# A change to a kernel

A Trainium2 kernel in raw Bass. Each change is traced through the code before it is run; then its result is given, and at the end why.

## The inputs

From the reference program:

~~~python
D_MODEL = 1024
BATCH = 1
SEQ = 256
DEPTH = 2
HEAD_DIM = 64
FOX_HEADS = 4
SB_HEADS = 4
MLA_HEADS = 4
MLA_Q_RANK = 256
MLA_KV_RANK = 128
MLA_NOPE_DIM = 64
MLA_ROPE_DIM = 32
MLA_V_DIM = 128
ROPE_THETA = 10000.0
BLOCK_Q = 128
FOX_W = FOX_HEADS * HEAD_DIM
SB_W = SB_HEADS * HEAD_DIM
MLA_W = MLA_HEADS * MLA_V_DIM
MIX_W = FOX_W + SB_W + MLA_W
IN_SPLITS = (FOX_W, FOX_W, FOX_W, FOX_HEADS, SB_W, SB_W, SB_W, MLA_Q_RANK, MLA_KV_RANK, MLA_ROPE_DIM)
IN_W = sum(IN_SPLITS)
PEER_HEADS = 8
PEER_NKEYS = 128
PEER_EXPERTS = PEER_NKEYS * PEER_NKEYS
PEER_QDIM = 128
PEER_TOPK = 16
TOKEN_CHUNK = 128
PLE_DIM = 256
EPS = 1e-6
kernel_name = "hymba_fox_stickbreak_mla_peer_trunk"
_drawn_inputs = setup_inputs
def setup_inputs(seed: int = 0) -> dict:
    key = jax.random.key(seed)
    ks = jax.random.split(key, 24)
    f32 = jnp.float32
    def normal(k, shape, scale):
        return jax.random.normal(k, shape, f32) * scale
    def gain(k, shape):
        return 1.0 + 0.02 * jax.random.normal(k, shape, f32)
    return {
        "x": normal(ks[0], (BATCH, SEQ, D_MODEL), 1.0),
        "p": normal(ks[1], (DEPTH, BATCH, SEQ, PLE_DIM), 1.0),
        "positions": jnp.broadcast_to(jnp.arange(SEQ, dtype=jnp.int32), (BATCH, SEQ)),
        "norm_mix_g": gain(ks[2], (DEPTH, D_MODEL)),
        "w_in": normal(ks[3], (DEPTH, D_MODEL, IN_W), D_MODEL ** -0.5),
        "b_forget": jax.random.uniform(ks[4], (DEPTH, FOX_HEADS), f32, 1.0, 5.0),
        "mla_q_norm_g": gain(ks[5], (DEPTH, MLA_Q_RANK)),
        "w_uq": normal(ks[6], (DEPTH, MLA_Q_RANK, MLA_HEADS * (MLA_NOPE_DIM + MLA_ROPE_DIM)), MLA_Q_RANK ** -0.5),
        "mla_kv_norm_g": gain(ks[7], (DEPTH, MLA_KV_RANK)),
        "w_ukv": normal(ks[8], (DEPTH, MLA_KV_RANK, MLA_HEADS * (MLA_NOPE_DIM + MLA_V_DIM)), MLA_KV_RANK ** -0.5),
        "mix_out_norm_g": gain(ks[9], (DEPTH, MIX_W)),
        "w_o": normal(ks[10], (DEPTH, MIX_W, D_MODEL), MIX_W ** -0.5),
        "norm_ffn_g": gain(ks[11], (DEPTH, D_MODEL)),
        "peer_w_query": normal(ks[12], (DEPTH, D_MODEL, PEER_HEADS * PEER_QDIM), D_MODEL ** -0.5),
        "peer_sub_keys": normal(ks[13], (DEPTH, PEER_HEADS, 2, PEER_NKEYS, PEER_QDIM // 2), (PEER_QDIM // 2) ** -0.5),
        "peer_u": normal(ks[14], (DEPTH, PEER_EXPERTS, D_MODEL), D_MODEL ** -0.5),
        "peer_v": normal(ks[15], (DEPTH, PEER_EXPERTS, D_MODEL), PEER_HEADS ** -0.5),
        "w_ple": normal(ks[16], (DEPTH, PLE_DIM, D_MODEL), PLE_DIM ** -0.5),
        "ple_norm_g": gain(ks[17], (DEPTH, D_MODEL)),
        "w_ple_gate": normal(ks[18], (DEPTH, D_MODEL, D_MODEL), D_MODEL ** -0.5),
        "final_norm_g": gain(ks[19], (D_MODEL,)),
    }
def setup_inputs(seed=0):
    import zlib
    import numpy as np
    out = dict(_drawn_inputs(seed))
    spreads = {}
    factors = {'mla_q_norm_g': 2.987, 'ple_norm_g': 24.427, 'final_norm_g': 8.086}
    for name, (base, spread) in spreads.items():
        noise = np.random.default_rng([zlib.crc32(name.encode()), seed]).standard_normal(out[name].shape)
        drawn = base * np.exp(spread * noise) if base else spread * noise
        out[name] = __import__('jax').numpy.asarray(drawn.astype(out[name].dtype))
    for name, factor in factors.items():
        out[name] = (out[name] * factor).astype(out[name].dtype)
    return out
~~~

## The kernel

This version passes the check below. Parts that the changes do not touch are left out, as marked.

~~~python
from contextlib import ExitStack
import numpy as np
import concourse.bass as bass
from concourse import mybir
ALU = mybir.AluOpType
ACT = mybir.ActivationFunctionType
AX_X = mybir.AxisListType.X
F32 = mybir.dt.float32
I32 = mybir.dt.int32
U32 = mybir.dt.uint32
P = 128
D = 1024
KT = D // P
SEQ, TILES, DEPTH = 256, 2, 2
STEPS = DEPTH * TILES
HEADS, HD = 4, 64
NOPE, ROPE, VD = 64, 32, 128
QK = NOPE + ROPE
QR, KVR = 256, 128
FOX_SCALE, MLA_SCALE = HD ** -0.5, QK ** -0.5
IN_W = 3 * 256 + 4 + 3 * 256 + QR + KVR + ROPE
EPS = 1e-6
PH, NKEY, TOPK = 8, 128, 16
EXPERTS = NKEY * NKEY
# ... lines 25 to 55 stand in the diff
SLAB = 2.4
FRONT = [5] + [SLAB] * KT
# ... lines 58 to 99 left out
        turn = Shares(stream, w)
# ... lines 101 to 123 left out
def trunk(nc, x, p_t, pos, gains, forget_b, ffn_g, final_g, w_in, w_latent, w_out, w_query, keys,
          rows, w_ple, w_gate, consts, out):
    with ExitStack() as ctx:
        def sb(name, shape, dt=F32):
            return ctx.enter_context(nc.sbuf_tensor(name, shape, dt))
        def sem(name):
            return ctx.enter_context(nc.semaphore(name))
# ... lines 131 to 137 stand in the diff
        wa = sb("wa", [P, 2048])
        wb = sb("wb", [P, 2048])
        cst = sb("cst", [P, C_W])
        gn = sb("gn", [P, DEPTH, G_W])
# ... lines 142 to 174 stand in the diff
        ssq = sb("ssq", [P, 3])
# ... lines 176 to 187 stand in the diff
        table_spare = sb("table_spare", [P, 1])
        pre = sb("pre", [P, RING])
# ... lines 190 to 192 left out
        acc = ctx.enter_context(nc.psum_tensor("acc", [P, 2, 512], F32))
        bank = [ctx.enter_context(nc.psum_tensor(f"bank{i}", [P, 512], F32)) for i in range(6)]
# ... lines 195 to 202 stand in the diff
        block_id = cst[:, C_BLOCK:C_BLOCK + HALF_P]
        fox_s = wa[:, 0:1024].rearrange("p (h k) -> p h k", h=HEADS)
        probsT = wa[:, 1024:2048].rearrange("p (t c) -> p t c", t=2)
        soft = wa[:, 0:1024].rearrange("p (t c) -> p t c", t=2)
        logb = wb[:, 0:1024].rearrange("p (t c) -> p t c", t=2)
# ... lines 208 to 213 stand in the diff
            return slice(r * HALF_P, (r + 1) * HALF_P)
        def cols_of(c):
            return slice(c * HALF_D, (c + 1) * HALF_D)
        def score(hp):
            hd, half = divmod(hp, 2)
            return bank[4 * half + hd // 4][:, hd % 4 * P:hd % 4 * P + P]
# ... lines 220 to 229 stand in the diff
        dotted = sem("dotted")
        gelued = sem("gelued")
# ... lines 232 to 235 left out
        ids_ready = sem("ids_ready")
# ... lines 237 to 242 left out
        normed = sem("normed")
# ... lines 244 to 247 left out
        cum_copied = sem("cum_copied")
# ... lines 249 to 259 left out
        latT_ready = sem("latT_ready")
# ... lines 261 to 288 left out
        stored = sem("stored")
# ... lines 290 to 294 left out
        order = weight_order()
        block = ctx.enter_context(nc.Block())
        def wait_products(eng, kind, s, last=KT):
            eng.wait_ge(weight_used, 1 + max(n for n, (a, k, b) in enumerate(order) if (a, b) == (kind, s) and k <= last))
# ... lines 299 to 302 left out
            def next_of(s, n=1):
                seen[s.name] = seen.get(s.name, 0) + n
                eng.wait_ge(s, seen[s.name])
            return next_of
        @block.sync
        def _(sp):
            def load(dst, src, s):
                sp.dma_start(dst, src).then_inc(s, 16)
# ... lines 311 to 319 left out
            source = {
# ... lines 321 to 323 left out
                "query": lambda l, k: w_query[l, 2 * k * P:2 * (k + 1) * P, :].rearrange("(a p) n -> p a n", p=P),
                "gate": lambda l, k: w_gate[l, 2 * k * P:2 * (k + 1) * P, :].rearrange("(a p) n -> p a n", p=P),
# ... lines 326 to 347 stand in the diff
                else:
                    dst = wring[:, n % WRING, 0:src.shape[1]]
# ... lines 350 to 363 stand in the diff
            for n in range(STEPS * PAIRS):
                w, k = divmod(n, PAIRS)
                if k % CHUNK_PAIRS == 0:
                    pool.wait_ge(ids_ready, n // CHUNK_PAIRS + 1)
# ... lines 368 to 376 left out
        def _(pe):
            next_of = waiter(pe)
            used = [0]
            def weights(ahead_by=0):
                n = used[0] + ahead_by
                pe.wait_ge(weight_in[n % WRING], 16 * (n // WRING + 1))
                return wring[:, n % WRING, :]
            def release(last):
                used[0] += 1
                last.then_inc(weight_used, 1)
# ... lines 387 to 408 left out
            def turn_rows(src):
                for half in range(2):
                    turn_half(src, half)
# ... lines 412 to 425 left out
            def head_scores(s, qT, kT, width, fox):
                l, t = layer_tile(s)
                for kt in range(t + 1):
                    for hd in range(HEADS):
                        o = bank[kt][:, hd * P:(hd + 1) * P]
# ... lines 431 to 437 stand in the diff
                last.then_inc(scored, 1)
            def turn_probs(s, src):
                l, t = layer_tile(s)
# ... lines 441 to 445 left out
            def weigh(s, dst, src, v, width):
                l, t = layer_tile(s)
                for hd in range(HEADS):
                    for kt in range(t + 1):
                        last = pe.matmul(dst[:, hd * width:(hd + 1) * width], src[:, kt, hd * P:(hd + 1) * P],
                                         v(kt, hd), start=(kt == 0), stop=(kt == t))
                last.then_inc(attended, 1)
            def front(s, turn):
# ... lines 454 to 460 stand in the diff
                        next_of(hT_ready)
                    if s == 0:
# ... lines 463 to 474 left out
            def ahead():
                n = ahead_turn[0]
# ... lines 477 to 483 stand in the diff
                    next_of(hT_ready, 2)
                for k in range(*first):
# ... lines 486 to 492 left out
            def leave(s, turn):
                l, t = layer_tile(s)
                cum, turned_lat = leave_banks(s)
# ... lines 496 to 510 left out
            def turn_group(g):
                next_of(group_in)
                for k in (2 * g, 2 * g + 1):
# ... lines 514 to 520 stand in the diff
                    for a in range(2):
# ... lines 522 to 543 stand in the diff
                next_of(rotated_ready)
                next_of(latent_copied, 4)
                for b, src in ((4, qf), (5, kf)):
# ... lines 547 to 611 left out
                for k in range(KT // 2):
# ... lines 613 to 617 left out
                    for half in range(2):
                        for a in range(2):
                            for hd in range(half * PH // 2, (half + 1) * PH // 2):
                                last = pe.matmul(bank[2 + half][:, hd % 4 * P:hd % 4 * P + P],
                                                 w[:, a * D + hd * P:a * D + (hd + 1) * P], hT[:, 2 * k + a, :],
                                                 start=(k == 0 and a == 0 and hd % 4 == 0),
                                                 stop=(k == KT // 2 - 1 and a == 1), skip_group_check=True)
# ... lines 625 to 659 stand in the diff
                    pe.wait_ge(acc_read, COPIES * s + COPIES // 2 * (half + 1))
                    turn_half(h[:, t, :], half)
                turn()
                def gate(c, k, w):
# ... lines 664 to 668 left out
                if s < STEPS - 1:
                    for k in range(KT // 2):
                        if k % (KT // 4) == 0:
                            next_of(hT_ready)
                        kept = l == DEPTH - 1 and k >= KEPT
# ... lines 674 to 696 left out
        def _(act):
            next_of = waiter(act)
            def experts(step, k):
# ... lines 700 to 707 left out
                act.activation(diag[:, j, :], block_id, ACT.Copy, scale=act_w[:, j:j + 1]).then_inc(diag_ready, 1)
            class GatedStream(Stream):
                def __call__(self, step, a, b):
                    if b > a:
                        act.wait_ge(gate_ready, CHUNKS + step if step else -(-b // CHUNK_PAIRS))
                    Stream.__call__(self, step, a, b)
            def exps(s, src, slot, scale):
                l, t = layer_tile(s)
                next_of(peak_ready)
                for hd in range(HEADS):
                    act.activation(src[:, hd, 0:(t + 1) * P], src[:, hd, 0:(t + 1) * P], ACT.Exp,
                                   bias=peak[:, slot, hd:hd + 1], scale=scale,
                                   accum_out=den[:, slot, hd:hd + 1]).then_inc(probs_ready, 1)
            def copy_probsT(s):
                l, t = layer_tile(s)
                next_of(probs_turned)
                for kt in range(t + 1):
                    act.activation(probsT[:, kt, :], bank[2 + kt][:, :], ACT.Copy).then_inc(probsT_ready, 1)
            def copy_heads(s):
                l, t = layer_tile(s)
                here = slice(t * P, (t + 1) * P)
                for b, qT, kT in zip(front_banks(s), (qTf, qTs), (kTf, kTs)):
                    q2 = b[:, 0:256].rearrange("p (g c) -> p g c", g=2)
                    pairs = qT[:].rearrange("p (g two) c -> p g two c", two=2)
                    for half in range(2):
                        r = slice(half * HD, (half + 1) * HD)
                        act.activation(pairs[r, :, half, :], q2[r, :, :], ACT.Copy).then_inc(heads_ready, 1)
                    act.activation(kT[:, :, here], b[:, 256:512].rearrange("p (g c) -> p g c", g=2),
                                   ACT.Copy).then_inc(heads_ready, 1)
            ahead_turn = [0]
            def ahead():
                n = ahead_turn[0]
                ahead_turn[0] += 1
                if n == 1:
                    act.wait_ge(angles_ready, 2)
                    act.activation(sin[:], ang[:], ACT.Sin).then_inc(trig_ready, 1)
                    act.activation(cos[:], turns_n[:], ACT.Sin).then_inc(trig_ready, 1)
# ... lines 745 to 750 left out
            def leave(s, turn):
# ... lines 752 to 767 left out
                for dst, b in zip((vf, vs), front_banks(s)[2:]):
                    act.activation(dst[:, t, :], b[:, 0:256], ACT.Copy).then_inc(heads_ready, 1)
                turn()
                turn()
            def rest(s, turn):
# ... lines 773 to 779 stand in the diff
                    kv = bank[3 + c][:, 0:384].rearrange("p (h c) -> p h c", h=2)
                    act.activation(kf[:, 2 * c:2 * c + 2, 0:NOPE], kv[:, :, 0:NOPE], ACT.Copy, scale=r).then_inc(latent_copied, 1)
                    act.activation(vm[:, t, 2 * c:2 * c + 2, :], kv[:, :, NOPE:NOPE + VD], ACT.Copy,
# ... lines 783 to 787 left out
                for kt in range(t + 1):
                    act.activation(lom[:, kt, :], bank[kt][:, :], ACT.Abs, scale=FOX_SCALE).then_inc(act_done, 1)
# ... lines 790 to 797 left out
                act.activation(qTm[0:QK, :, :], bank[4][0:QK, :].rearrange("p (h c) -> p h c", h=HEADS),
                               ACT.Copy).then_inc(full_ready, 1)
                act.activation(kTm[0:QK, :, here], bank[5][0:QK, :].rearrange("p (h c) -> p h c", h=HEADS),
                               ACT.Copy).then_inc(full_ready, 1)
# ... lines 802 to 815 left out
                for c in range(2):
                    next_of(query_half)
                    act.activation(queryT[:, 4 * c:4 * c + 4, :], bank[2 + c][:, :].rearrange("p (h c) -> p h c", h=4),
                                   ACT.Copy).then_inc(query_ready, 1)
                turn()
            def choose(s, c, turn):
# ... lines 822 to 825 left out
                if hs:
                    act.activation(best_v[:, hs], best_v[:, hs], ACT.Exp,
# ... lines 828 to 833 stand in the diff
                    next_of(act_done)
            def embed(s, turn):
                for _ in EMBED:
                    turn()
                act.activation(table_spare[:], ident[:, 0:1], ACT.Sigmoid).then_inc(act_done, 1)
                next_of(act_done)
                next_of(ple_r)
                for c in range(2):
                    if c == 0 or s >= STEPS - 2:
                        next_of(gate_half)
                    else:
                        wait_products(act, "gate", s)
                    act.activation(gate_s[:, c * 512:(c + 1) * 512], bank[2 + c][:, :], ACT.Sigmoid,
                                   scale=inv[:, 1, 0:1]).then_inc(sig_ready, 1)
# ... lines 848 to 850 left out
        def _(dve):
            next_of = waiter(dve)
            def link(ins):
                ins.then_inc(dve_done, 1)
                next_of(dve_done)
            def experts(step, k):
# ... lines 857 to 860 left out
                dve.tensor_tensor_reduce(out=u, in0=u, in1=xc[:, step % 2, :], scale=1.0, scalar=0.0,
                                         op0=ALU.mult, op1=ALU.add, accum_out=pre[:, j:j + 1]).then_inc(dotted, 1)
# ... lines 863 to 876 left out
            def squares(src, i, junk):
# ... lines 878 to 886 stand in the diff
                    src = bank[c][:, :].rearrange("p (k c) -> p k c", k=4)
                    if gain is None:
                        ins = dve.tensor_copy(hT[:, 4 * c:4 * c + 4, :], src)
# ... lines 890 to 893 left out
            def peaks(s, dst, slot, scale, fox):
                l, t = layer_tile(s)
                next_of(scored)
# ... lines 897 to 909 stand in the diff
                dve.tensor_scalar(peak[:, slot, :], peak[:, slot, :], -scale, None, ALU.mult).then_inc(peak_ready, 1)
            def copy_group(g, l):
# ... lines 912 to 914 left out
                dve.tensor_tensor(hT[:, k:k + 2, :], bank[5][:, k * P:(k + 2) * P].rearrange("p (k c) -> p k c", k=2),
                                  gain, ALU.mult).then_inc(group_hT, 1)
            def normalised(dst, src, slot, width):
                next_of(probs_ready, HEADS)
                link(dve.reciprocal(den[:, slot, :], den[:, slot, :]))
                dve.tensor_tensor(dst, src.rearrange("p (h c) -> p h c", h=HEADS),
                                  den[:, slot, :].unsqueeze(2).broadcast_to([P, HEADS, width]),
                                  ALU.mult).then_inc(group_in, 1)
            def angles():
# ... lines 924 to 930 left out
                for bits in (6, 14, 22, None):
                    part = float(np.float32(rest)) if bits is None else float(np.floor(rest * 2.0 ** (bits - 0)) / 2.0 ** (bits - 0))
# ... lines 933 to 942 left out
                dve.tensor_scalar(n2, n2, -1.0, float(np.pi / 2), ALU.mult, ALU.add).then_inc(angles_ready, 1)
# ... lines 944 to 968 left out
            def leave(s, turn):
# ... lines 970 to 982 left out
                dve.tensor_copy(lat[:, QR:], b4[:, 260:388]).then_inc(normed, 1)
                dve.tensor_copy(rot[:, HEADS, :], b4[:, 388:420]).then_inc(latents_left, 1)
# ... lines 985 to 990 left out
                dve.tensor_tensor(latT[:], leave_banks(s)[1][:, 0:384].rearrange("p (k c) -> p k c", k=3),
                                  gn[:, l, G_Q:G_Q + 3].unsqueeze(2).broadcast_to([P, 3, P]),
                                  ALU.mult).then_inc(latT_ready, 1)
                turn()
# ... lines 995 to 1010 stand in the diff
                link(dve.tensor_scalar(qf[:, :, 0:NOPE], q3[:, :, 0:NOPE], r, None, ALU.mult))
# ... lines 1012 to 1021 left out
                dve.tensor_copy(kf[:, :, NOPE:QK],
                                rotated[:, HEADS:HEADS + 1, :].broadcast_to([P, HEADS, ROPE])).then_inc(rotated_ready, 1)
# ... lines 1024 to 1037 left out
                dve.tensor_tensor(lom3, lom3, strict4, ALU.mult).then_inc(lom_ready, 1)
# ... lines 1039 to 1055 left out
                dve.tensor_copy(y[:, 256:512], bank[4][:, 256:512]).then_inc(group_in, 1)
# ... lines 1057 to 1063 left out
                dve.tensor_tensor(y[:, 512:1024].rearrange("p (h c) -> p h c", h=HEADS),
                                  bank[5][:, :].rearrange("p (h c) -> p h c", h=HEADS),
                                  den[:, 1, :].unsqueeze(2).broadcast_to([P, HEADS, VD]), ALU.mult).then_inc(normed, 1)
                turn()
                turn()
                if s == 0:
                    next_of(turned)
                    dve.tensor_tensor(hT[:, KT // 2:, :], bank[2][:, :].rearrange("p (k c) -> p k c", k=4),
                                      gn[:, l, G_OUT + KT // 2:G_OUT + KT].unsqueeze(2).broadcast_to([P, 4, P]),
                                      ALU.mult).then_inc(hT_ready, 1)
                else:
                    copy_hT(gn[:, l, G_OUT:G_OUT + KT])
# ... lines 1076 to 1082 stand in the diff
                if t == 0:
                    next_of(row_gain_in, 16)
                xs = xc[:, s % 2, :]
                for i, (banks, slab) in enumerate(out_banks(s)):
# ... lines 1087 to 1096 stand in the diff
                        if i == 2:
                            dve.tensor_tensor(xs[:, c * 512:(c + 1) * 512], part, row_gain[:, c * 512:(c + 1) * 512],
# ... lines 1099 to 1105 stand in the diff
                for _ in range(KT // 2 + 1):
                    turn()
# ... lines 1108 to 1123 left out
                link(ins)
            def choose(s, c, turn):
# ... lines 1126 to 1135 stand in the diff
                link(dve.tensor_copy(top_f[:, halves], top_i[:, halves]))
                pairs = wa[:, h0 * 256:(h0 + n) * 256].rearrange("p (h a b) -> p h a b", h=n, a=TOPK)
# ... lines 1138 to 1168 left out
                cols = slice(h0 * TOPK, (h0 + n) * TOPK)
                dve.tensor_scalar(ids[:, s % 2, cols], a, float(l * EXPERTS), None, ALU.add).then_inc(ids_ready, 1)
                hs = gate_heads(s, c)
                if hs:
# ... lines 1173 to 1176 left out
                    dve.tensor_tensor(gate[:, s % 2].rearrange("p (h k) -> p h k", k=TOPK)[:, hs], best_v[:, hs],
                                      gsum[:, 1, hs].unsqueeze(2).broadcast_to([P, n, TOPK]),
                                      ALU.mult).then_inc(gate_ready, 1)
# ... lines 1180 to 1187 left out
                dve.wait_ge(acc_read, COPIES * w)
            def embed(s, turn):
# ... lines 1190 to 1196 stand in the diff
                for c in range(2):
# ... lines 1198 to 1204 stand in the diff
                        next_of(lift_read)
# ... lines 1206 to 1212 stand in the diff
                if t == 0:
# ... lines 1214 to 1220 stand in the diff
def constants():
    c = np.zeros((P, C_W), np.float32)
    i = np.arange(P)
# ... lines 1224 to 1235 stand in the diff
    return c
def kernel(x, p, positions, norm_mix_g, w_in, b_forget, mla_q_norm_g, w_uq, mla_kv_norm_g, w_ukv,
# ... lines 1238 to 1275 left out
~~~

## The check

Each version is built for the chip and then run in the instruction-level simulator with its race detector on. The run must end, and the outputs must be finite and agree with the reference within bounds. A version can fail by a data race, a semaphore race, a deadlock, NaN or inf, wrong values, a read of memory that it has not written, or a refusal by the build. The simulator fills memory that was never written with NaN and refuses most reads of bytes that still belong to an earlier tile. The race detector takes semaphore waits and drains, with what follows from them, as order. Queue order serves between TensorE's matmuls and transposes, except in the row-tile case below; on another engine it does not order a compute instruction's write after an earlier compute instruction's read, whatever the distance. It also counts as data races, when nothing orders them, two engines on one PSUM bank and 32-partition quadrant, reads included; two matmuls from different row tiles of one tiling mode into one bank and quadrant; and two Pool instructions in which different Q7 cores both read or both write the same 16 partitions, the cores being counted from each operand's start partition. A wait on an engine's compute instruction covers its earlier compute instructions. Most reads of SBUF or PSUM bytes last written under another tensor's name are refused, padding included.

## Change 1, to the kernel above

~~~diff
--- before.py
+++ after.py
@@ -25,31 +25,30 @@
 PAIRS = PH * TOPK
 RING = 8
 WRING, WSLOT = 3, 2048
-HELD = KT // 2
+HELD = KT // 2 + 1
 KEPT = WRING
+OUT_HELD = KT // 2 - 1
 NEG = -1e30
 HALF = ROPE // 2
-C_ID, C_LE, C_GT, C_ONE, C_CAUSAL, C_STRICT, C_SEL, C_FREQ, C_IOTA = 0, 128, 256, 384, 512, 640, 768, 1280, 1296
-C_LATER, C_BLOCK = 1312, 1440
-C_W = 1504
+C_ID, C_LE, C_GT, C_STRICT, C_LATER, C_BLOCK, C_FREQ, C_IOTA, C_ONE = 0, 128, 256, 384, 512, 640, 704, 720, 736
+C_W = 737
 HALF_P, HALF_D = P // 2, D // 2
 TILES_PE = [(0, 0), (1, 1), (1, 0), (0, 1)]
 COPIES = len(TILES_PE)
 G_MIX, G_Q, G_KV, G_OUT, G_PLE, G_W = 0, 8, 10, 11, 19, 27
 IN_LOADS = [("in", k) for k in range(KT)]
-REST_LOADS = [("latent", 0)] + [("out", k) for k in range(KT // 2)] + \
-             [("keys", 0)]
-EMBED_LOADS = [("ple", 0)] + [("gate", k) for k in range(KT // 2)]
+REST_LOADS = [("out", k) for k in range(OUT_HELD)]
+EMBED_LOADS = [("gate", k) for k in range(KT // 2)]
 CHUNKS, CHUNK_HEADS = 4, PH // 4
 CHUNK_PAIRS = CHUNK_HEADS * TOPK
 def layer_tile(s):
     return s // TILES, s % TILES
 def weight_order():
-    order = [(kind, k, 0) for kind, k in REST_LOADS]
+    order = [(kind, k, 0) for kind, k in REST_LOADS] + [("ple", 0, 0)]
     for w in range(STEPS):
         if w >= 1:
             order += [(kind, k, w - 1) for kind, k in EMBED_LOADS
-                      if w < STEPS - 1 or kind == "gate" and k < KEPT]
+                      if w < STEPS - 1 or k < KEPT]
         if w + 1 < STEPS:
             order += [(kind, k, w + 1) for kind, k in (IN_LOADS if w >= 1 else []) + REST_LOADS]
     return order
@@ -131,7 +130,6 @@
         ring = sb("ring", [P, RING, 2 * D])
         wring = sb("wring", [P, WRING, WSLOT])
         h = sb("h", [P, TILES, D])
-        rows_n = sb("rows_n", [P, D])
         hT = sb("hT", [P, KT, P])
         y = sb("y", [P, D])
         xc = sb("xc", [P, 2, D])
@@ -142,33 +140,25 @@
         fb = sb("fb", [P, DEPTH, HEADS])
         row_gain = sb("row_gain", [P, D])
         held = sb("held", [P, HELD, WSLOT])
-        pT = sb("pT", [P, DEPTH * 2, SEQ])
+        held_latent = sb("held_latent", [P, 6 * 256])
+        held_keys = sb("held_keys", [P, PH * NKEY])
+        lifts = sb("lifts", [P, TILES, D])
         posi = sb("posi", [P, TILES], I32)
         posf = sb("posf", [P, TILES])
         ang = sb("ang", [P, TILES, HALF])
         turns_n = sb("turns_n", [P, TILES, HALF])
-        sin = sb("sin", [P, TILES, HALF])
-        cos = sb("cos", [P, TILES, HALF])
         qTf = sb("qTf", [P, HEADS, P])
         kTf = sb("kTf", [P, 2, SEQ])
         qTs = sb("qTs", [P, HEADS, P])
         kTs = sb("kTs", [P, 2, SEQ])
         vf = sb("vf", [P, TILES, 256])
         vs = sb("vs", [P, TILES, 256])
-        qTm = sb("qTm", [P, HEADS, P])
         kTm = sb("kTm", [P, HEADS, SEQ])
         vm = sb("vm", [P, TILES, HEADS, VD])
         zf = sb("zf", [P, 3, HEADS])
         logf = sb("logf", [P, TILES, HEADS])
         F8 = sb("F8", [P, HEADS])
         FT = sb("FT", [P, SEQ])
-        lat = sb("lat", [P, QR + KVR])
-        latT = sb("latT", [P, 3, P])
-        qf = sb("qf", [P, HEADS, QK])
-        kf = sb("kf", [P, HEADS, QK])
-        rot = sb("rot", [P, HEADS + 1, ROPE])
-        rot_p = sb("rot_p", [P, 4, HEADS + 1, HALF])
-        rotated = sb("rotated", [P, HEADS + 1, ROPE])
         peak = sb("peak", [P, 2, HEADS])
         den = sb("den", [P, 2, HEADS])
         ffn_r = sb("ffn_r", [P, 2])
@@ -176,12 +166,7 @@
         inv = sb("inv", [P, 4, 3])
         top_v = sb("top_v", [P, 2 * PH, TOPK])
         top_i = sb("top_i", [P, 2 * PH, TOPK], U32)
-        top_f = sb("top_f", [P, 2 * PH, TOPK])
         best_v = sb("best_v", [P, PH, TOPK])
-        best_i = sb("best_i", [P, PH, TOPK], U32)
-        part_i = sb("part_i", [P, 2, PH, TOPK], U32)
-        part_f = sb("part_f", [P, 2, PH, TOPK])
-        part_id = sb("part_id", [P, 2, PH, TOPK])
         gsum = sb("gsum", [P, 2, PH])
         gate = sb("gate", [P, 2, PAIRS])
         ids = sb("ids", [P, 2, PAIRS], I32)
@@ -195,8 +180,7 @@
         ident = cst[:, C_ID:C_ID + P]
         tri_le = cst[:, C_LE:C_LE + P]
         tri_gt = cst[:, C_GT:C_GT + P]
-        ones = cst[:, C_ONE:C_ONE + P]
-        causal = cst[:, C_CAUSAL:C_CAUSAL + P]
+        ones = cst[:, C_ONE:C_ONE + 1].broadcast_to([P, P])
         strict = cst[:, C_STRICT:C_STRICT + P]
         not_later = cst[:, C_LATER:C_LATER + P]
         iota = cst[:, C_IOTA:C_IOTA + TOPK]
@@ -208,6 +192,20 @@
         lom = wb[:, 1024:2048].rearrange("p (t c) -> p t c", t=2)
         mla_s = wb[:, 1024:2048].rearrange("p (h k) -> p h k", h=HEADS)
         gate_s = wb[:, 0:1024]
+        lat = wa[:, 512:512 + QR + KVR]
+        latT = wa[:, 0:3 * P].rearrange("p (k c) -> p k c", k=3)
+        rot = wb[:, 0:(HEADS + 1) * ROPE].rearrange("p (h c) -> p h c", h=HEADS + 1)
+        rot_p = wa[:, 1024:1024 + 4 * (HEADS + 1) * HALF].rearrange("p (i h c) -> p i h c", i=4, h=HEADS + 1)
+        rotated = wa[:, 1600:1600 + (HEADS + 1) * ROPE].rearrange("p (h c) -> p h c", h=HEADS + 1)
+        qf = wb[:, 1024:1024 + HEADS * QK].rearrange("p (h c) -> p h c", h=HEADS)
+        kf = wb[:, 1408:1408 + HEADS * QK].rearrange("p (h c) -> p h c", h=HEADS)
+        qTm = y[:, 512:1024].rearrange("p (h c) -> p h c", h=HEADS)
+        sin, cos = ang, turns_n
+        top_f = top_i[:].bitcast(F32)
+        part_f, part_id = (y[:, i * 256:(i + 1) * 256].rearrange("p (two h k) -> p two h k", two=2, h=PH) for i in range(2))
+        part_i = part_f.bitcast(U32)
+        best_i = part_i[:, 1]
+        pT = (lifts[:, 1, 0:2 * SEQ].rearrange("p (a s) -> p a s", a=2), kTf[:])
         hT_next = xc[:, 1, :].rearrange("p (k c) -> p k c", k=KT)
         queryT = y[:, :].rearrange("p (h c) -> p h c", h=PH)
         def rows_of(r):
@@ -220,10 +218,15 @@
         x_in = [sem(f"x_in{t}") for t in range(TILES)]
         consts_in = sem("consts_in")
         small_in = sem("small_in")
-        late_in = sem("late_in")
+        pT_in = [sem(f"pT_in{l}") for l in range(DEPTH)]
+        held_latent_in = sem("held_latent_in")
+        held_keys_in = sem("held_keys_in")
         row_gain_in = sem("row_gain_in")
         held_in = [sem(f"held_in{i}") for i in range(HELD)]
         lift_read = sem("lift_read")
+        lift_made = sem("lift_made")
+        lift_copied = sem("lift_copied")
+        latent_done = sem("latent_done")
         weight_in = [sem(f"weight_in{i}") for i in range(WRING)]
         weight_used = sem("weight_used")
         row_in = [sem(f"row_in{i}") for i in range(RING)]
@@ -326,22 +329,38 @@
                 "ple": lambda l, k: w_ple[l].rearrange("(a p) n -> p a n", p=P),
                 "keys": lambda l, k: keys[l],
             }
+            def slab(i):
+                return held[:, i, :].rearrange("p (a n) -> p a n", a=2)
+            def load_p(l):
+                load(pT[l], p_t[l * 2 * P:(l + 1) * 2 * P, :].rearrange("(a p) s -> p a s", p=P), pT_in[l])
             for n, (kind, k, s) in enumerate(order):
                 if n >= WRING:
                     sp.wait_ge(weight_used, n - WRING + 1)
                 l, t = layer_tile(s)
-                if (kind, k, t) == ("keys", 0, 0):
-                    if l:
-                        sp.wait_ge(ids_ready, CHUNKS * TILES * l)
-                    for i in range(HELD):
-                        load(held[:, i, :].rearrange("p (a n) -> p a n", a=2), source["query"](l, i), held_in[i])
-                if (kind, k, s) == ("in", 2, TILES):
+                if n == 0:
+                    load(held_latent[:], source["latent"](0, 0), held_latent_in)
+                if n == WRING:
+                    load(slab(HELD - 1), source["out"](0, OUT_HELD), held_in[HELD - 1])
+                    for i in range(HELD - 1):
+                        load(slab(i), source["query"](0, i), held_in[i])
+                    load(held_keys[:], source["keys"](0, 0), held_keys_in)
+                    load_p(0)
+                if (kind, k, s) == ("in", 0, TILES):
                     sp.wait_ge(ids_ready, CHUNKS * TILES)
+                    load(held_latent[:], source["latent"](1, 0), held_latent_in)
+                if (kind, s) == ("in", TILES) and 1 <= k <= HELD - 1:
+                    load(slab(k - 1), source["query"](1, k - 1), held_in[k - 1])
+                if (kind, k, s) == ("in", 5, TILES):
+                    load(slab(HELD - 1), source["out"](1, OUT_HELD), held_in[HELD - 1])
+                if (kind, k, s) == ("in", 6, TILES):
+                    load(held_keys[:], source["keys"](1, 0), held_keys_in)
+                if (kind, k, s) == ("in", 7, TILES):
                     load(row_gain[:], ffn_g[1].partition_broadcast(P), row_gain_in)
                 if (kind, k, s) == ("gate", 2, STEPS - 2):
                     sp.wait_ge(query_ready, 2 * STEPS)
-                    load(held[:, 0, :].rearrange("p (a n) -> p a n", a=2), source["ple"](l, 0), held_in[0])
-                    load(held[:, 1, :].rearrange("p (a n) -> p a n", a=2), source["gate"](l, KEPT), held_in[1])
+                    load_p(1)
+                    load(slab(0), source["ple"](l, 0), held_in[0])
+                    load(slab(1), source["gate"](l, KEPT), held_in[1])
                 src = source[kind](l, k)
                 if len(src.shape) == 3:
                     dst = wring[:, n % WRING, :].rearrange("p (a n) -> p a n", a=2)
@@ -350,14 +369,13 @@
                 sp.dma_start(dst, src).then_inc(weight_in[n % WRING], 16)
                 if n == WRING - 1:
                     load(row_gain[:], ffn_g[0].partition_broadcast(P), row_gain_in)
-                    load(pT[:], p_t.rearrange("(a p) s -> p a s", p=P), late_in)
             sp.wait_ge(ids_ready, CHUNKS * STEPS)
             load(row_gain[:], final_g.partition_broadcast(P), row_gain_in)
             for t in range(TILES):
                 for c in range(2):
                     sp.wait_ge(result_ready, 2 * t + c + 1)
                     cols = slice(c * 512, (c + 1) * 512)
-                    sp.dma_start(out[t * P:(t + 1) * P, cols], (y, rows_n)[t][:, cols]).then_inc(stored, 16)
+                    sp.dma_start(out[t * P:(t + 1) * P, cols], (y, wa[:, D:])[t][:, cols]).then_inc(stored, 16)
             sp.wait_ge(stored, 16 * 2 * TILES)
         @block.gpsimd
         def _(pool):
@@ -431,7 +449,7 @@
                         keys_at = slice(kt * P, (kt + 1) * P)
                         if fox:
                             pe.matmul(o, qT[:, hd, :], kT[:, hd // 2, keys_at], start=True, stop=False)
-                            last = pe.matmul(o, cst[:, C_SEL + hd * P:C_SEL + (hd + 1) * P], FT[:, keys_at],
+                            last = pe.matmul(o, ident[:, hd:hd + 1].broadcast_to([P, P]), FT[:, keys_at],
                                              start=False, stop=True)
                         else:
                             last = pe.matmul(o, qT[0:width, hd, :], kT[0:width, hd, keys_at], start=True, stop=True)
@@ -454,7 +472,7 @@
                 if s == 0:
                     pe.wait_ge(consts_in, 32)
                 next_of(normed)
-                turn_rows(rows_n)
+                turn_rows(y)
                 turn()
                 for k in range(KT):
                     if k % (KT // 2) == 0:
@@ -477,7 +495,7 @@
                 ahead_turn[0] += 1
                 if n == 3:
                     next_of(normed)
-                    turn_rows(rows_n)
+                    turn_rows(y)
                 first = {10: (0, 2), 12: (2, 3), 14: (3, 5), 16: (5, 8)}.get(n, (0, 0))
                 second = {35: (0, 8)}.get(n, (0, 0))
                 if n == 10:
@@ -514,7 +532,11 @@
                     last = pe.transpose(bank[5][:, k * P:(k + 1) * P], y[:, k * P:(k + 1) * P], ident)
                 last.then_inc(group_turned, 1)
             def project_out(s, k):
-                w = weights()
+                l, t = layer_tile(s)
+                kept = k == OUT_HELD
+                if kept and t == 0:
+                    next_of(held_in[HELD - 1], 16)
+                w = held[:, HELD - 1, :] if kept else weights()
                 g = min(k, 2)
                 first, stop = k <= 2, k != 2
                 for c in range(2):
@@ -522,22 +544,27 @@
                         last = pe.matmul(out_banks(s)[g][0][c][:, :], hT[:, 2 * k + a, :],
                                          w[:, a * D + c * 512:a * D + c * 512 + 512],
                                          start=(first and a == 0), stop=(stop and a == 1), skip_group_check=True)
-                    if c == 0 and k == KT // 2 - 1:
+                    if kept:
                         last.then_inc(out_half, 1)
-                release(last)
+                if not kept:
+                    release(last)
             def rest(s, turn):
                 l, t = layer_tile(s)
-                next_of(latT_ready)
-                next_of(cum_copied)
-                if s != 1:
+                if s == 1:
+                    next_of(lift_copied, 2)
+                else:
+                    next_of(latT_ready)
+                    next_of(cum_copied)
                     next_of(heads_ready, 8)
-                w = weights()
+                if t == 0:
+                    next_of(held_latent_in, 16)
+                w = held_latent
                 for k in range(2):
                     pe.matmul(bank[2][:, 0:384], latT[:, k, :], w[:, k * 384:(k + 1) * 384], start=(k == 0), stop=(k == 1))
                 for c in range(2):
                     last = pe.matmul(bank[3 + c][:, 0:384], latT[:, 2, :], w[:, 768 + c * 384:768 + (c + 1) * 384],
                                      start=True, stop=True)
-                release(last)
+                last.then_inc(latent_done, 1)
                 turn()
                 head_scores(s, qTf, kTf, HD, True)
                 turn()
@@ -625,35 +652,45 @@
                         if k == KT // 2 - 1:
                             last.then_inc(query_half, 1)
                     turn()
-                w = weights()
+                if t == 0:
+                    next_of(held_keys_in, 16)
+                w = held_keys
                 for hp in range(2 * PH):
                     if hp % PH == 0:
                         next_of(query_ready)
                     b = hp % 2 * 64
                     last = pe.matmul(score(hp), queryT[b:b + 64, hp // 2, :], w[b:b + 64, hp // 2 * P:(hp // 2 + 1) * P],
                                      start=True, stop=True)
-                    if hp == PH - 1:
+                    if hp % PH == PH - 1:
                         last.then_inc(keys_half, 1)
-                release(last)
-                turn()
+                turn()
+            def products(l, t, w, b):
+                for c in range(2):
+                    for k in range(2):
+                        last = pe.matmul(b[c][:, :], pT[l][:, k, t * P:(t + 1) * P],
+                                         w[:, k * D + c * 512:k * D + c * 512 + 512], start=(k == 0), stop=(k == 1))
+                return last
             def choose(s, c, turn):
+                if (s, c) == (0, 1):
+                    next_of(latT_ready)
+                    next_of(cum_copied)
+                    pe.wait_ge(pT_in[0], 16)
+                    products(0, 0, weights(), bank[2:4]).then_inc(lift_made, 1)
+                elif (s, c) == (0, 3):
+                    next_of(lift_copied, 2)
+                    release(products(0, 1, weights(), bank[2:4]))
                 for _ in CHOOSE:
                     turn()
             def lift(s):
                 l, t = layer_tile(s)
-                if s == 0:
-                    pe.wait_ge(late_in, 16)
+                if l == 0:
+                    return
                 if s == STEPS - 2:
                     next_of(held_in[0], 16)
+                    pe.wait_ge(pT_in[1], 16)
                 if s == STEPS - 1:
                     pe.wait_ge(lift_read, 2)
-                w = weights() if l < DEPTH - 1 else held[:, 0, :]
-                for c in range(2):
-                    for k in range(2):
-                        last = pe.matmul(bank[4 + c][:, :], pT[:, 2 * l + k, t * P:(t + 1) * P],
-                                         w[:, k * D + c * 512:k * D + c * 512 + 512], start=(k == 0), stop=(k == 1))
-                if l < DEPTH - 1:
-                    release(last)
+                products(l, t, held[:, 0, :], bank[4:6])
             def embed(s, turn):
                 l, t = layer_tile(s)
                 for half in range(2):
@@ -773,7 +810,9 @@
                 l, t = layer_tile(s)
                 here = slice(t * P, (t + 1) * P)
                 turn()
-                wait_products(act, "latent", s)
+                act.wait_ge(latent_done, s + 1)
+                if s == 1:
+                    act.wait_ge(ids_ready, CHUNKS)
                 next_of(latent_r)
                 r = inv[:, 1, 1:2]
                 for c in range(2):
@@ -828,6 +867,14 @@
                                    scale=ffn_r[:, s % 2:s % 2 + 1]).then_inc(gate_exp, 1)
                 for _ in CHOOSE[4:]:
                     turn()
+                if (s, c) in ((0, 1), (0, 3)):
+                    if c == 1:
+                        next_of(lift_made)
+                    else:
+                        wait_products(act, "ple", 0)
+                    for half in range(2):
+                        act.activation(lifts[:, c // 2, half * 512:(half + 1) * 512], bank[2 + half][:, :],
+                                       ACT.Copy).then_inc(lift_copied, 1)
             def begin(w):
                 if w == 0:
                     act.activation(table_spare[:], ident[:, 0:1], ACT.Gelu).then_inc(act_done, 1)
@@ -878,9 +925,9 @@
                 link(dve.tensor_tensor_reduce(out=junk, in0=src, in1=src, scale=1.0, scalar=0.0,
                                               op0=ALU.mult, op1=ALU.add, accum_out=ssq[:, i:i + 1]))
             def norm_rows(src):
-                squares(src, 0, rows_n[:, :])
+                squares(src, 0, y[:, :])
                 rsqrt([D])
-                dve.tensor_scalar(rows_n[:, :], src, inv[:, 1, 0:1], None, ALU.mult).then_inc(normed, 1)
+                dve.tensor_scalar(y[:, :], src, inv[:, 1, 0:1], None, ALU.mult).then_inc(normed, 1)
             def copy_hT(gain, hT=hT):
                 for c in range(2):
                     next_of(turned)
@@ -897,13 +944,13 @@
                 for kt in range(t + 1):
                     src = bank[kt][:, :].rearrange("p (h k) -> p h k", h=HEADS)
                     o = dst[:, :, kt * P:(kt + 1) * P]
-                    mask = causal.unsqueeze(1).broadcast_to([P, HEADS, P])
+                    later = strict.unsqueeze(1).broadcast_to([P, HEADS, P])
                     if fox:
                         link(dve.tensor_tensor(o, src, F8[:, :].unsqueeze(2).broadcast_to([P, HEADS, P]), ALU.add))
                         if kt == t:
-                            link(dve.tensor_tensor(o, o, mask, ALU.add))
+                            link(dve.scalar_tensor_tensor(out=o, in0=later, scalar=NEG, in1=o, op0=ALU.mult, op1=ALU.add))
                     elif kt == t:
-                        link(dve.tensor_tensor(o, src, mask, ALU.add))
+                        link(dve.scalar_tensor_tensor(out=o, in0=later, scalar=NEG, in1=src, op0=ALU.mult, op1=ALU.add))
                     else:
                         link(dve.tensor_copy(o, src))
                 link(dve.tensor_reduce(peak[:, slot, :], dst[:, :, 0:(t + 1) * P], AX_X, ALU.max))
@@ -995,16 +1042,17 @@
                 next_of(cum_ready)
                 cum = leave_banks(s)[0]
                 link(dve.tensor_scalar(F8[:], cum[:, 0:HEADS], 1.0 / FOX_SCALE, None, ALU.mult))
-                dve.tensor_copy(FT[0:HEADS, t * P:(t + 1) * P], cum[0:HEADS, P:2 * P]).then_inc(cum_copied, 1)
-                squares(lat[:, 0:QR], 0, rows_n[:, 0:QR])
-                squares(lat[:, QR:], 1, rows_n[:, QR:QR + KVR])
+                dve.tensor_scalar(FT[0:HEADS, t * P:(t + 1) * P], cum[0:HEADS, P:2 * P], -1.0 / FOX_SCALE, None,
+                                  ALU.mult).then_inc(cum_copied, 1)
+                squares(lat[:, 0:QR], 0, wa[:, 1024:1024 + QR])
+                squares(lat[:, QR:], 1, wa[:, 1024:1024 + KVR])
                 rsqrt([QR, KVR], latent_r)
                 turn()
             def rest(s, turn):
                 l, t = layer_tile(s)
                 here = slice(t * P, (t + 1) * P)
                 turn()
-                wait_products(dve, "latent", s)
+                dve.wait_ge(latent_done, s + 1)
                 q3 = bank[2][:, 0:384].rearrange("p (h c) -> p h c", h=HEADS)
                 r = inv[:, 1, 0:1]
                 link(dve.tensor_scalar(rot[:, 0:HEADS, :], q3[:, :, NOPE:QK], r, None, ALU.mult))
@@ -1076,7 +1124,7 @@
                 next_of(group_in, 2)
                 bounds = ((0, 256), (256, 512), (512, 1024))
                 for i, (a, b) in enumerate(bounds):
-                    squares(y[:, a:b], i, rows_n[:, a:b])
+                    squares(y[:, a:b], i, wa[:, a:b])
                 rsqrt([b - a for a, b in bounds])
                 for _ in range(KT // 2):
                     turn()
@@ -1087,10 +1135,8 @@
                     if i < 2:
                         wait_products(dve, "out", s, slab)
                     for c in range(2):
-                        if i == 2 and c == 0:
+                        if i == 2:
                             next_of(out_half)
-                        elif i == 2:
-                            wait_products(dve, "out", s, slab)
                         part = h[:, t, c * 512:(c + 1) * 512]
                         link(dve.scalar_tensor_tensor(out=part, in0=banks[c][:, :], scalar=inv[:, 1, i:i + 1],
                                                       in1=part, op0=ALU.mult, op1=ALU.add))
@@ -1099,7 +1145,7 @@
                                               ALU.mult).then_inc(normed, 1)
                 turn()
                 copy_hT(None)
-                squares(h[:, t, :], 0, rows_n[:, :])
+                squares(h[:, t, :], 0, wa[:, 0:D])
                 rsqrt([D])
                 link(dve.tensor_copy(ffn_r[:, s % 2:s % 2 + 1], inv[:, 1, 0:1]))
                 link(dve.tensor_scalar(xs, xs, inv[:, 1, 0:1], None, ALU.mult))
@@ -1126,10 +1172,8 @@
                 l, t = layer_tile(s)
                 h0, n = c * CHUNK_HEADS, CHUNK_HEADS
                 hs = slice(h0, h0 + n)
-                if c == 0:
+                if c % (CHUNKS // 2) == 0:
                     next_of(keys_half)
-                elif c == CHUNKS // 2:
-                    wait_products(dve, "keys", s)
                 top16(range(2 * h0, 2 * (h0 + n)), top_v, top_i, score, lambda i: wb[:, i * P:(i + 1) * P], turn)
                 turn()
                 halves = slice(2 * h0, 2 * (h0 + n))
@@ -1190,7 +1234,7 @@
                 l, t = layer_tile(s)
                 turn()
                 copy_hT(gn[:, l, G_PLE:G_PLE + KT])
-                squares(h[:, t, :], 0, rows_n[:, :])
+                squares(h[:, t, :], 0, wa[:, 0:D])
                 rsqrt([D], ple_r)
                 for _ in EMBED[1:]:
                     turn()
@@ -1198,7 +1242,13 @@
                     next_of(sig_ready)
                     g = gate_s[:, c * 512:(c + 1) * 512]
                     part = h[:, t, c * 512:(c + 1) * 512]
-                    link(dve.tensor_tensor(g, g, bank[4 + c][:, :], ALU.mult))
+                    if l == 0:
+                        if c == 0:
+                            next_of(lift_copied, 2)
+                        made = lifts[:, t, c * 512:(c + 1) * 512]
+                    else:
+                        made = bank[4 + c][:, :]
+                    link(dve.tensor_tensor(g, g, made, ALU.mult))
                     ins = dve.tensor_tensor(part, part, g, ALU.add)
                     if s == STEPS - 2:
                         ins.then_inc(lift_read, 1)
@@ -1206,7 +1256,7 @@
                     else:
                         link(ins)
                     if l == DEPTH - 1:
-                        squares(part, 1 + c, rows_n[:, c * 512:(c + 1) * 512])
+                        squares(part, 1 + c, wa[:, c * 512:(c + 1) * 512])
             def finish(t):
                 link(dve.tensor_tensor(ssq[:, 0:1], ssq[:, 1:2], ssq[:, 2:3], ALU.add))
                 rsqrt([D])
@@ -1214,7 +1264,7 @@
                     next_of(row_gain_in, 16)
                 for c in range(2):
                     cols = slice(c * 512, (c + 1) * 512)
-                    dve.scalar_tensor_tensor(out=(y, rows_n)[t][:, cols], in0=h[:, t, cols], scalar=inv[:, 1, 0:1],
+                    dve.scalar_tensor_tensor(out=(y, wa[:, D:])[t][:, cols], in0=h[:, t, cols], scalar=inv[:, 1, 0:1],
                                              in1=row_gain[:, cols], op0=ALU.mult, op1=ALU.mult).then_inc(result_ready, 1)
             walk(Stream(experts), {"front": front, "leave": leave, "rest": rest, "choose": choose, "embed": embed, "lift": lambda s: None,
                                         "begin": begin, "finish": finish, "ahead": ahead})
@@ -1224,12 +1274,9 @@
     c[:, C_ID:C_ID + P] = np.eye(P)
     c[:, C_LE:C_LE + P] = i[:, None] <= i[None, :]
     c[:, C_GT:C_GT + P] = i[:, None] > i[None, :]
-    c[:, C_ONE:C_ONE + P] = 1.0
-    c[:, C_CAUSAL:C_CAUSAL + P] = np.where(i[None, :] <= i[:, None], 0.0, NEG)
+    c[:, C_ONE] = 1.0
     c[:, C_STRICT:C_STRICT + P] = i[:, None] < i[None, :]
     c[:, C_LATER:C_LATER + P] = np.where(i[:, None] < i[None, :], 0.0, NEG)
-    for hd in range(HEADS):
-        c[hd, C_SEL + hd * P:C_SEL + (hd + 1) * P] = -1.0 / FOX_SCALE
     c[:, C_FREQ:C_FREQ + HALF] = np.float32(10000.0) ** (-np.arange(HALF, dtype=np.float32) / np.float32(HALF))
     c[:, C_IOTA:C_IOTA + TOPK] = np.arange(TOPK)
     c[:, C_BLOCK:C_BLOCK + HALF_P] = np.tile(np.eye(HALF_P), (2, 1))
~~~

### Trace

1. Hunks in order.
- Constants: HELD 4→5, `OUT_HELD` 3, `C_W` 737. Latent, keys and out slab 3 leave the weight ring; `ple` is ordered once.
- Buffers: `rows_n`, `sin`, `cos`, `qTm`, `lat`, `latT`, `qf`, `kf`, `rot*`, `top_f`, `best_i`, `part_*` become views of `wa`, `wb`, `y`, `ang`, `turns_n`, `top_i`. New: `held_latent`, `held_keys`, `lifts`. `pT` becomes views of `lifts[:, 1]` and `kTf`.
- Semaphores: `pT_in`, `held_latent_in`, `held_keys_in`, `lift_made`, `lift_copied`, `latent_done`.
- Sync: load positions and output source `wa[:, D:]`.
- PE: Fox selector, kept out slab, latent, keys, layer-0 ple products in banks 2, 3.
- ACT: new waits; copies of banks 2, 3 to `lifts`.
- DVE: junk buffers, mask by `strict`, scaled FT, new waits, `lifts` in embed.

2. Space. Bytes per partition added: slab 8192, `held_latent` 6144, `held_keys` 4096, `lifts` 8192, total 26624. Removed: `rows_n` 4096, `pT` 4096, constants 767·4=3068, `qTm` 2048, `lat`/`latT`/`qf`/`kf` 6144, `rot*` 2560, `sin`/`cos` 256, `top_f` 1024, `best_i` 512, `part_*` 3072, total 26876. The kernel shrinks by 252.

3. Ring order. Entries: out0–2 of s=0 (n=0..2), ple (3), out0–2 of s=1 (4..6), gate0–3 of s=0, in0–7 of s=2, and so on. Can sync stall? At n=3 it waits for `weight_used` 1, which `project_out(0,0)` gives; then it loads slab 4. PE reaches k=3 only after releasing k=0, so `held_in[4]` reaches 16. PE takes ple with `weights()` at (0,1) without release, and the same `used[0]`=3 at (0,3) with release. `wait_products(act, "ple", 0)` needs 4, which that release supplies.

4. The layer-1 refills. At ("in",0,2) sync waits `ids_ready` 8, so choose(1,3) is finished, and latent, query, out and keys reads of s=1 precede it. Gate0–3 of s=0 were already issued, so nothing earlier needs a later load. Slabs 0–3 refill at k=1..4, slab 4 at 5, keys at 6. PE waits at t==0 with counts 16 then 32 match two loads each. `held_in[0]` gets a third load at gate 2 of s=2, after `query_ready` 8, matching the third wait in `lift`.

5. Out products. `i < 2` still waits on slabs 0 and 1; group 2 is k=2,3. With k=3 kept, `last.then_inc(out_half, 1)` fires for both c, and DVE takes `next_of(out_half)` for both. Two increments, two waits per step.

6. Does loading `pT` collide? `pT[0]` is `lifts[:, 1, 0:512]`, read by products(0,0) columns 0:128 and products(0,1) columns 128:256. ACT overwrites `lifts[:, 1]` only after the ple release, attached to the last matmul. `pT[1]` is `kTf`, loaded after `query_ready` 8; the last `kTf` read, head_scores(3), is earlier on PE, whose matmuls complete in order. Both views keep the tensor name they are written under.

7. Banks 2, 3 at (0,1). The query banks were freed by the two `query_ready` waits in keys. Scores use banks 0, 1, 4, 5. PE waits `latT_ready` and `cum_copied` of s=1 first, moved from rest(1). `lift_made` releases ACT; its two copies give `lift_copied` 2, which PE requires at (0,3); the second pair gives 4, required by rest(1) before bank 2 is written. DVE embed takes 2 at s=0, 4 at s=1. The place of leave(1) in the walk is left out, so whether it precedes choose(0,1) is not visible. The `heads_ready` wait of s=1 is also in an omitted place; the old rest(1) equally lacked it there.

8. Must `latT` of s=1 survive in `wa`? It occupies 0:384. Choose chunk c uses `pairs` at c·512 to c·512+512 (h0=2c), so chunks 1–3 use 512:2048 and only chunk 0 touches `latT`. `rot[HEADS]` at `wb` 128:160 likewise: score scratch `i*P` for chunk 1 starts at 512. With leave(1) between chunks 0 and 1, both live on; the scratch of the omitted middle lines cannot be checked. `lat` at 512:896 is transposed before `latT` is made, hence before chunk 1 can overwrite it.

9. `kf` at `wb` 1408:1792 is written by ACT in rest. Could it hit choose(0,3)'s scratch at 1536:2048? `act.wait_ge(ids_ready, CHUNKS)` at s=1 closes that. For s≥2, `latent_done` follows that step's `latT_ready` on DVE, after the previous choose.

10. `lom` at `wb` 1024:2048 covers `qf` and `kf`. ACT reads the stick-breaking scores; PE transposes `qf`/`kf` right after the Fox scores, and the later score group completes after them. `rot_p` and `rotated` (`wa` 1024:1760) are consumed before `rotated_ready`; `fox_s` overwrites `latT` only after `scored`, behind the latent matmuls on PE. ACT's `probsT` follows `probs_turned`, later in the same chain.

11. `y`. `norm_rows` writes it, PE transposes it, then `qTm` takes 512:1024, read by MLA scores before DVE writes the MLA heads there. `part_f`/`part_id` take 0:512 while PE may still read `queryT`. Keys hp 0..7 read heads 0–3, exactly 0:512; `keys_half` at hp=7 precedes chunk 0, and hp 8..15 read 512:1024. No overlap. For s=1, `qTm` is written behind the `ids_ready` 4 wait. finish(0) waits for the final gain, loaded after `ids_ready` 16, so choose(3) is done with `y`.

12. In-place conversions: `top_f` over `top_i`, `part_f` over `part_i`, same width and order. `best_i` is `part_i[:, 1]`; the quotient/remainder order is in left-out lines. Sin works in place on `ang` and `turns_n` after `angles_ready` 2.

13. Values. FT becomes −cum/FOX_SCALE; the stationary `ident[:, hd:hd+1]` broadcast has 1 only at row hd, so it selects the same product as before. Mask: `strict` is 1 where the column exceeds the row, times NEG, plus the score: identical. The MLA form has one PSUM input, within the one-PSUM-input limit that the Trainium skill's PSUM page gives for a VectorE instruction.

14. Junk in `wa` during embed and before the projection: attended products have been consumed, so PE reads of `soft` and `probsT` are over. finish(1) writes `wa[:, D:]`, while final embed junk stays in 0:1024; storing waits `result_ready`.

15. No fault followed from the printed lines. The riskiest new access is keeping `latT` and `rot` of s=1 in `wa`/`wb` across choose(0); the chunk-indexed slices of `pairs` and the score scratch, with PE's `next_of(latT_ready)` at (0,1), support it. The forecast is a pass, with remaining doubt in the omitted walk and scratch lines.

Verdict before the run: it passes the check (chance of passing: 79 in 100).

### Result

The version passed the check. It also gave the right result on a Trainium2 chip.

## Why change 1 passed

A near version deadlocked:

~~~text
DeadlockException: Deadlock detected!
simulate(): machine quiescent with 53 timeline(s) still parked — deadlock:
  core 0 I-102: parked on SemWait { wait: SyncWait { sync_type: semaphore, id: 121, ant_name: Some("weight_used"), wait_mode: sem_ge_imm, wait_value: Some(11), wait_reg: None }, receive_overhead_ns: 0 }
  core 0 I-11140: parked on SemWait { wait: SyncWait { sync_type: semaphore, id: 194, ant_name: Some("sig_ready"), wait_mode: sem_ge_imm, wait_value: Some(2), wait_reg: None }, receive_overhead_ns: 7 }
[cut]
~~~

From that version to this one:

~~~diff
--- before.py
+++ after.py
@@ -679,7 +679,5 @@
                 elif (s, c) == (0, 3):
                     next_of(lift_copied, 2)
-                    last = products(0, 1, weights(), bank[2:4])
-                    last.then_inc(lift_made, 1)
-                    used[0] += 1
+                    release(products(0, 1, weights(), bank[2:4]))
                 for _ in CHOOSE:
                     turn()
@@ -871,5 +869,8 @@
                     turn()
                 if (s, c) in ((0, 1), (0, 3)):
-                    next_of(lift_made)
+                    if c == 1:
+                        next_of(lift_made)
+                    else:
+                        wait_products(act, "ple", 0)
                     for half in range(2):
                         act.activation(lifts[:, c // 2, half * 512:(half + 1) * 512], bank[2 + half][:, :],
~~~

The easiest break is the bookkeeping of the shared `ple` load. `weight_order()` gives it one ring entry, n=3, but PE reads it twice: `weights()` at (0,1) without a release, and `release(products(0, 1, weights(), bank[2:4]))` at (0,3). That `release` advances `used[0]` and also increments `weight_used`. ACT's second copy therefore waits on `wait_products(act, "ple", 0)`, which is 1+3 = 4, and the increment sits on the last matmul of the second product.

The rule comes from the code: every ring entry must add one to `weight_used`, because `sp.wait_ge(weight_used, n - WRING + 1)` and `wait_products` count entries by their place in `order`.

The near version put `lift_made` on that matmul and wrote `used[0] += 1`, so the slot index advanced but the semaphore did not. Entries 0 to 10 end with gate 3 of s=0, so PE could supply only 10 of 11. Sync at n=13 needs 11, and so does ACT's `wait_products(act, "gate", s)` at s=0. The message shows a wait for `weight_used` 11. The one for `sig_ready` 2 is likely DVE in embed(0), wanting the sigmoid that ACT withholds. I-102 is likely the sync wait; its engine is not named.

The trace in hindsight. The forecast was right. Step 3 decided it: it placed `ple` at n=3, gave the entry one release at (0,3) and recounted ACT's wait as 4. It did not follow the count on to 11.

Step 4 is false in "so choose(1,3) is finished": `ids_ready` is incremented before the `if hs:` gate product in the same call. The refill still holds, since the weight reads come earlier.

Steps 7 and 8 rest on the left-out walk, and step 10's later score group on left-out lines; that the `qf`/`kf` loop follows the Fox scores is printed, though its body is not. The result settles, for this run, the open doubts about leave(1)'s place and the scratch. The space total of step 2 recounts to 252 bytes saved.

To carry over. When a ring entry is read by two products, or its completion is moved to another semaphore, check that the entry still adds exactly one to the counter by which later loads and waits are numbered.
